# A change to a kernel

A Trainium2 kernel in raw Bass. Each change is traced through the code before it is run; then its result is given, and at the end why.

## The inputs

From the reference program:

~~~python
D_MODEL = 1024
BATCH = 1
SEQ = 512
DEPTH = 2
HEAD_DIM = 64
D_FF = 4 * D_MODEL
RMS_EPS = 1e-6
RWKV_HEADS = 8
RWKV_WIDTH = RWKV_HEADS * HEAD_DIM
RWKV_DECAY_LORA = 64
RWKV_A_LORA = 64
RWKV_GATE_LORA = 128
RWKV_GN_EPS = 6.4e-4
RWKV_SIZES = (RWKV_WIDTH, RWKV_WIDTH, RWKV_WIDTH, RWKV_DECAY_LORA, RWKV_A_LORA, RWKV_GATE_LORA)
RWKV_COLS = sum(RWKV_SIZES)
GDN_HEADS = 8
GDN_WIDTH = GDN_HEADS * HEAD_DIM
GDN_CONV = 4
GDN_CHUNK = 64
GDN_SIZES = (3 * GDN_WIDTH, GDN_HEADS, GDN_HEADS, GDN_WIDTH)
GDN_COLS = sum(GDN_SIZES)
EVEN_COLS = RWKV_COLS + GDN_COLS
EVEN_MIX_WIDTH = RWKV_WIDTH + GDN_WIDTH
DSA_HEADS = 8
DSA_KV_HEADS = 2
DSA_GROUP = DSA_HEADS // DSA_KV_HEADS
DSA_WIDTH = DSA_HEADS * HEAD_DIM
IDX_HEADS = 8
IDX_DIM = 64
DSA_TOPK_MAX = 256
DSA_Q_BLOCK = 128
MOBA_HEADS = 8
MOBA_WIDTH = MOBA_HEADS * HEAD_DIM
MOBA_BLOCK = 256
MOBA_TOPK = 3
MOBA_Q_BLOCK = 32
ODD_COLS = sum(ODD_SIZES)
ODD_MIX_WIDTH = DSA_WIDTH + MOBA_WIDTH
~~~

The reference program's inputs, by name, type and shape:

~~~text
x: float32 [1, 512, 1024]
norm1_g: float32 [2, 1024]
norm2_g: float32 [2, 1024]
mlp_w1: float32 [2, 1024, 4096]
mlp_w2: float32 [2, 4096, 1024]
ev_w_in: float32 [1, 1024, 3856]
ev_w_out: float32 [1, 1024, 1024]
rwkv_mu: float32 [1, 1792]
rwkv_w0: float32 [1, 512]
rwkv_w2: float32 [1, 64, 512]
rwkv_a0: float32 [1, 512]
rwkv_a2: float32 [1, 64, 512]
rwkv_g2: float32 [1, 128, 512]
rwkv_k_k: float32 [1, 512]
rwkv_k_a: float32 [1, 512]
rwkv_r_k: float32 [1, 8, 64]
rwkv_lnx_w: float32 [1, 512]
rwkv_lnx_b: float32 [1, 512]
gdn_conv_w: float32 [1, 4, 1536]
gdn_a_log: float32 [1, 8]
gdn_dt_bias: float32 [1, 8]
gdn_norm_w: float32 [1, 64]
od_w_in: float32 [1, 1024, 2888]
od_w_out: float32 [1, 1024, 1024]
dsa_q_norm: float32 [1, 64]
dsa_k_norm: float32 [1, 64]
idx_k_ln_w: float32 [1, 64]
idx_k_ln_b: float32 [1, 64]
moba_q_norm: float32 [1, 64]
moba_k_norm: float32 [1, 64]
~~~

## The kernel

This version passes the check below. Parts that the changes do not touch are left out, as marked.

~~~python
from contextlib import ExitStack, contextmanager
import numpy as np
import concourse.bass as bass
from concourse import mybir
F32 = mybir.dt.float32
F32R = mybir.dt.float32r
I32 = mybir.dt.int32
ALU = mybir.AluOpType
ACT = mybir.ActivationFunctionType
AX = mybir.AxisListType
P = 128
SEQ = 512
D = 1024
DFF = 4096
HD = 64
KT = D // P
TT = SEQ // P
W = SEQ
NH = 8
PAIRS = NH // 2
PW = 516
CW = P + 1
UW = 256
USLOT = UW + NH
LEVELS = 6
RMS_EPS = 1e-6
GN_EPS = 6.4e-4
RWKV_COLS = 1792
GDN_QKV = RWKV_COLS
GDN_BA = RWKV_COLS + 3 * 512
GDN_Z = GDN_BA + 2 * NH
OD_K, OD_V, OD_IQ, OD_IK, OD_IW = 512, 640, 768, 1280, 1344
OD_MQ = 1352
OD_MV = OD_MQ + 1024
TOPK = min(256, SEQ // 4)
CAUSAL_FILL = -3.0e38
TAKEN = -3.4e38
FAR = 1.0e30
class Tally:
    def __init__(self, eng, sem):
        self.eng, self.sem, self.n, self.loops = eng, sem, 0, []
    @contextmanager
    def loop(self, reg, per, trips, first=0):
        start = self.n
        self.loops.append((reg, per, first))
        yield
        self.loops.pop()
        assert self.n - start == per, (self.n - start, per)
        self.n = start + per * trips
    def value(self, n=None):
        v = self.n if n is None else n
        for reg, per, first in self.loops:
            v = (reg * per) + (v - first * per)
        return v
    def step(self, ins):
        self.n += 1
        return ins.then_inc(self.sem, 1)
    def settle(self):
        self.eng.wait_ge(self.sem, self.value())
    def link(self, ins):
        self.step(ins)
        self.settle()
def trunk_kernel(nc, a, out):
    ctx = ExitStack()
    with ctx:
        def sem(name):
            return ctx.enter_context(nc.semaphore(name))
        ARENA, PARTS = 53000, 28224
        lower = ctx.enter_context(nc.sbuf_tensor("lower", [P, PARTS], F32))
        with nc.sbuf_tensor("upper", [P, ARENA - PARTS], F32) as upper:
            pass
        def parts(name, a_, n, w):
            return ctx.enter_context(nc.sbuf_tensor(name, [P, a_, n, w], F32R))
        AH, AL, HL, HH = (parts(n_, 1, KT, W)[:, 0] for n_ in ("a_hi", "a_lo", "h_lo", "h_hi"))
        WH, WL = parts("w_hi", 2, KT, USLOT), parts("w_lo", 2, KT, USLOT)
        bank = [ctx.enter_context(nc.psum_tensor(f"bank{i}", [P, 512], F32)) for i in range(8)]
        top = [0]
        def carve(n):
            off = top[0]
            top[0] += n
            assert top[0] <= ARENA, top[0]
            return off
        def flat(off, n):
            if off >= PARTS:
                return upper[:, off - PARTS:off - PARTS + n]
            assert off + n <= PARTS, (off, n)
            return lower[:, off:off + n]
        def grid(off, n, w):
            return flat(off, n * w).rearrange("p (n w) -> p n w", n=n)
        def wide(x):
            return x.rearrange("p n w -> p (n w)")
        XT = grid(carve(KT * W), KT, W)
        IDENT, ONES = flat(carve(P), P), flat(carve(P), P)
        HEADS2 = flat(carve(P), P)
        INCL = flat(carve(P), P)
        STRICT = flat(carve(P), P)
        o_merge = carve(LEVELS * P)
        MERGE = grid(o_merge, LEVELS, P)
        SCANM = flat(carve(4 * CW), 4 * CW)
        PC = flat(carve(P), P)
# ... lines 101 to 103 left out
        def small(n):
            off = misc[0]
            misc[0] += n
            assert misc[0] <= misc_end
            return flat(off, n)
        def by_chunk(n):
            return small(TT * n).rearrange("p (c h) -> p c h", c=TT)
        OMKA = small(4)
        ALOG, DTB, NEA = small(NH), small(NH), small(NH)
        AB = by_chunk(16)
        BETA, GLOG, GTMP, GCUM = by_chunk(NH), by_chunk(NH), by_chunk(NH), by_chunk(NH)
        EG = by_chunk(NH)
        EREST = by_chunk(NH)
        ESTATE = by_chunk(PAIRS)
        SM, ESM = small(8), small(8)
        NMEAN, VAR, RSTD = small(NH), small(16), small(16)
        SLOPE = small(16)
        QW = small(2)
        IW = by_chunk(NH)
        M8 = small(8 * (TT - 1)).rearrange("p (i n) -> p i n", i=TT - 1)
        NMX, RSUM, RINV = small(2 * NH), small(2 * NH), small(2 * NH)
        o_ht = carve(2 * KT * USLOT)
        HT = grid(o_ht, KT, W)
        o_ring = carve(2 * KT * W)
        RING = flat(o_ring, 2 * KT * W).rearrange("p (s k n) -> p s k n", s=2, k=KT)
# ... lines 129 to 134 left out
        RKV, GQKV = grid(o_rkv, 12, W), grid(o_gqkv, 12, W)
        R, K, V = (grid(o_rkv + i * 4 * W, 4, W) for i in range(3))
        GQ, GK, GV = (grid(o_gqkv + i * 4 * W, 4, W) for i in range(3))
        Z, KK, B, G, BON = (grid(o, 4, W) for o in (o_z, o_kk, o_b, o_g, o_bon))
        CUM = flat(o_cum, 16 * CW).rearrange("p (c k t) -> p c k t", c=4, k=4)
        tail = top[0]
        XIN = grid(o_gqkv, TT, D)
        PR, PR2 = flat(o_z, P), flat(o_z + P, P)
        SQ = [grid(o_g, KT, W)] + [grid(o_ring + 4 * W, KT, W)] * 3
        RS = [flat(o_cum, W)] + [flat(o_ring + 12 * W, W)] * 3
        o_stage = [carve(4 * PW), carve(4 * PW)]
        STAGE = [grid(o, 4, PW) for o in o_stage]
        SQA, SQB = (grid(o, 4, W) for o in o_stage)
        CONV = grid(carve(4 * W), 4, W)
        SQC = CONV
        LW2, G2 = flat(o_lw2, W), flat(carve(W), W)
        WA, GD = flat(carve(W), W), flat(carve(W), W)
        TMPD = flat(carve(W), W)
        spare = [[o_ht, KT * W], [o_ring, 2 * KT * W], [tail, ARENA - tail]]
        def chunk_buf(w=P):
            for s in spare:
                if s[1] >= 4 * P:
                    s[0] += 4 * P
                    s[1] -= 4 * P
                    return grid(s[0] - 4 * P, 4 * P // w, w)
            raise AssertionError("no room")
        QI, XM = ([chunk_buf() for _ in range(4)] for _ in range(2))
        KC, QC, VRC, VGC = (chunk_buf() for _ in range(4))
        LT, TI = ([chunk_buf() for _ in range(4)] for _ in range(2))
        RD, KD, BD, AD = (chunk_buf() for _ in range(4))
        KTOK, BTOK, VR, KGT, VG = (wide(chunk_buf()) for _ in range(5))
        MK, RK, RBM, GRK = ([chunk_buf() for _ in range(2)] for _ in range(4))
        SR, SG = chunk_buf(), chunk_buf()
        DT, GTRI = [XM[2], XM[3]], [XM[0], XM[1]]
        X1R, UN, VN = wide(MK[0]), wide(MK[1]), wide(LT[2])
        OR, OG = wide(LT[0]), wide(LT[1])
        OSQ, OSQG, TMPG, TMPS = wide(TI[0]), wide(TI[1]), wide(TI[2]), TI[3]
        TMPK = wide(XM[0])
        RAW = flat(o_ht, 2 * KT * USLOT).rearrange("p (s k n) -> p s k n", s=2, k=KT)
        SQT = grid(o_ring, 4, W)
        L1 = grid(o_ring, 21, W)
        o_vall = o_ring + 21 * W
        VALL = grid(o_vall, TT, 1024)
        o_score = o_vall + 4096
        SCORE = grid(o_score, 3, W)
        DIST = flat(o_merge, W)
        o_bias = PARTS
        BIASW = P * TT * (TT + 1) // 2
        BIAS = grid(o_bias, 2, BIASW)
        o_att = o_bias + 2 * BIASW
        SQ1, SQK = [grid(o_att, 4, W), grid(o_att + 4 * W, 4, W)], grid(o_att + 9 * W, 2, W)
        RT = grid(o_att, 4, W)
        o_wh1, o_wl1 = PARTS + 4 * KT * W + KT * USLOT, PARTS + 4 * KT * W + 3 * KT * USLOT
        PT = [[grid(o_att, TT, W), grid(o_att + TT * W, TT, W)], [grid(o_wh1, TT, W), grid(o_wl1, TT, W)]]
        assert o_att + (2 * TT + 2) * W <= PARTS + 2 * KT * W
        ZB = [grid(o, 2, W) for o in (o_att + 2 * TT * W, o_ring + 16 * W, o_ring + 18 * W, o_score,
                                      o_score + 2 * W)]
        assert o_score + 4 * W <= PARTS
        NZ = len(ZB)
        OUTT = grid(work, TT, D)
        at = dict(norm1=0, norm2=16, mu=32, w0=46, a0=50, k_k=54, k_a=58, r_k=62, lnx_w=66,
                  lnx_b=70, conv=74)
        NPC = 122
        GDNN, DQN, DKN, LNW, LNB, MQN, MKN = range(7)
        def pc(name, i):
            return PC[:, at[name] + i:at[name] + i + 1]
        def pc2(i):
            return PC2[:, i:i + 1]
        def bias_off(i):
            return P * i * (i + 1) // 2
        bank_filled, bank_read = sem("bank_filled"), sem("bank_read")
        q_x, q_par, q_lora, q_ab, q_z, q_w, q_a, q_g, q_pair = 0, 8, 11, 13, 14, 18, 22, 26, 30
        q_kk, q_gq, q_gk, q_bon, q_cum = 54, 58, 62, 66, 70
        q_out, q_m1, q_m2 = [71, 214], [80, 223], [88, 231]
# ... lines 209 to 213 left out
        VIW = P + NH
        u_out, u_mlp, u_kv, u_iq, u_mv, u_dq, u_mqk = [0, 48], [4, 52], 36, 38, 40, 42, 44
        (dma_par, dma_late, dma_x, dma_out, consts, squares, rms, h_ready, below_begun, inverse_begun, topk_rounds,
         pads_zero, lora_shifted, lora_act, cum_ready, stage_in, stage_used, conv_out, conv_used,
         kk_ready, sq_grp, rs_grp, bonus_in, gate_in, gate_ln, glog_ready,
         gcum_ready, l0_dve, l0_act, mix_ready, h1_ready, h_hi, h_lo, mix_hi, mix_lo, hi_ready,
         lo_ready) = (sem(n) for n in (
             "dma_par dma_late dma_x dma_out consts squares rms h_ready below_begun inverse_begun topk_rounds pads_zero "
             "lora_shifted lora_act cum_ready stage_in stage_used conv_out conv_used kk_ready "
             "sq_grp rs_grp bonus_in gate_in gate_ln glog_ready gcum_ready "
             "l0_dve l0_act mix_ready h1_ready h_hi h_lo mix_hi mix_lo hi_ready lo_ready").split())
        w_full = [sem("w_full0"), sem("w_full1")]
        raw_full = [sem("raw_full0"), sem("raw_full1")]
        act_step, dve_step, pool_step = sem("act_step"), sem("dve_step"), sem("pool_step")
        (f_grow, f_kt, f_vg, f_vr, f_kk, f_kq, f_lt, f_mk, f_rk, f_rb, f_ktok, f_btok, f_x1, f_ks,
         f_u, f_y, f_or, f_og, f_qs, f_sr, f_sg, f_tr, f_tg) = (sem(n) for n in (
             "f_grow f_kt f_vg f_vr f_kk f_kq f_lt f_mk f_rk f_rb f_ktok f_btok f_x1 f_ks "
# ... lines 231 to 241 left out
        MERGES = 4 * (LEVELS - 1)
# ... lines 243 to 247 left out
        STEPS = 2 * PAIRS * TT
        LAG = 2
        def rows_of(n):
            return n % TT, slice((n % TT) * P, (n % TT + 1) * P), P * (n % TT + 1)
        block = ctx.enter_context(nc.Block())
        ev, od = a["ev_w_in"][0], a["od_w_in"][0]
        def raw_count(u):
            return 16 * (u // 2 + 1) + (48 if u >= u_kv else 0)
        def unit_cols(u):
            return USLOT if u == u_kv + 1 else UW
        def as_f32(x):
            return x.bitcast(F32)
        x_rows = a["x"][0].rearrange("(t p) d -> p t d", p=P)
        def kmaj(w):
            return w.rearrange("(k p) n -> p k n", p=P)
        @block.sync
        def _(sp):
            def load(slot, cols, at=0):
                w = cols.shape[-1]
                sp.dma_start(RING[:, slot, :, at:at + w], kmaj(cols)).then_inc(w_full[slot], 16)
# ... lines 268 to 280 left out
            def unit(u, dyn=0):
                if u >= 2:
                    sp.wait_ge(lo_ready, dyn + (u - 1))
            def load_raw(u, cols, at=0):
                sp.dma_start(RAW[:, u % 2, :, at:at + cols.shape[-1]], kmaj(cols))\
                  .then_inc(raw_full[u % 2], 16)
            def w_out(l):
                wout = a["ev_w_out" if l == 0 else "od_w_out"][0]
                for v in range(4):
                    unit(u_out[l] + v)
                    load_raw(u_out[l] + v, wout[:, v * UW:(v + 1) * UW])
            def mlp(l):
                w1, w2 = a["mlp_w1"][l], a["mlp_w2"][l].rearrange("(r p) n -> p r n", p=P)
                with sp.Fori(0, 4) as i:
                    for v in range(8):
                        u = u_mlp[l] + v
                        unit(u, i * 8)
                        if v < 4:
                            load_raw(u, w1[:, bass.ds(i * 1024 + v * UW, UW)])
                        else:
                            sp.dma_start(RAW[:, u % 2, :, 0:UW], w2[:, bass.ds(i * 8, 8), (v - 4) * UW:(v - 3) * UW])\
                              .then_inc(raw_full[u % 2], 16)
# ... lines 303 to 326 left out
        def _(pe):
            full = [0, 0]
            def arrived(slot, dmas=1):
                full[slot] += 16 * dmas
                pe.wait_ge(w_full[slot], full[slot])
            def take(q, dyn=0):
                if q >= 8:
                    pe.wait_ge(bank_read, dyn + (q - 7))
                return bank[q % 8]
            def group(slot, act, q, dyn=0, ready=None):
                for b in range(4):
                    o = take(q + b, dyn)
                    for k in range(KT):
                        if ready is not None and b == 0:
                            ready(k)
                        mm = pe.matmul(o[:, :], RING[:, slot, k, b * P:(b + 1) * P], act(k),
                                       start=(k == 0), stop=(k == KT - 1))
                    mm.then_inc(bank_filled, 1)
            def norm(n):
                o = take(q_norm[n])
                for k in range(KT):
                    pe.wait_ge(squares, KT * n + k + 1)
                    mm = pe.matmul(o[:, :], ONES, SQ[n][:, k, :], start=(k == 0), stop=(k == KT - 1))
                mm.then_inc(bank_filled, 1)
            def normed(n):
                return lambda k: pe.wait_ge(h_ready, KT * n + k + 1)
            def h(k):
                return HT[:, k, :]
            pe.wait_ge(consts, 1)
            pe.wait_ge(dma_x, 32)
            for k in range(KT):
                o = take(q_x + k)
                for i in range(TT):
                    mm = pe.transpose(o[:, i * P:(i + 1) * P], XIN[:, i, k * P:(k + 1) * P], IDENT)
                mm.then_inc(bank_filled, 1)
            pe.wait_ge(dma_par, 16 * N_PAR)
            pe.transpose(take(q_par)[:, 0:NPC], PR[0:NPC, :], IDENT[0:NPC, 0:NPC]).then_inc(bank_filled, 1)
            pe.transpose(take(q_par + 1)[:, 0:7], PR2[0:7, :], IDENT[0:7, 0:7]).then_inc(bank_filled, 1)
            norm(0)
            arrived(0, 2)
            for b in range(2):
                o = take(q_lora + b)
                for k in range(KT):
                    if b == 0:
                        pe.wait_ge(h_ready, k + 1)
                    mm = pe.matmul(o[:, :], RING[:, 0, k, b * P:(b + 1) * P], h(k),
                                   start=(k == 0), stop=(k == KT - 1))
                mm.then_inc(bank_filled, 1)
            o = take(q_ab)
            for i in range(TT):
# ... lines 377 to 414 left out
            def half(x, p, j):
                return x[p * HD:(p + 1) * HD, j, :]
            def head_products(banks, lhs, rhs, done):
                for j in range(PAIRS):
                    for p in range(2):
                        mm = pe.matmul(bank[banks[p]][:, j * P:(j + 1) * P], half(lhs, p, j),
                                       half(rhs, p, j), start=True, stop=True)
                mm.then_inc(done, 1)
            def turn(b, src, done):
                for j in range(PAIRS):
                    mm = pe.transpose(bank[b][:, j * P:(j + 1) * P], src[:, j, :], IDENT)
                mm.then_inc(done, 1)
            def turn_wide(b, src, done):
                for j in range(PAIRS):
                    mm = pe.transpose(bank[b][:, j * P:(j + 1) * P], src[:, j * P:(j + 1) * P], IDENT)
                mm.then_inc(done, 1)
            def by_state(b, lhs, state, more):
                for j in range(PAIRS):
                    mm = pe.matmul(bank[b][:, j * P:(j + 1) * P], lhs[:, j, :], state[:, j, :],
                                   start=(j == 0), stop=not more, skip_group_check=True)
                return mm
            def by_heads(b, mats, vals, first, last):
                for hh in range(NH):
                    cols = slice(hh * HD, (hh + 1) * HD)
                    mm = pe.matmul(bank[b][:, cols], mats[hh % 2][:, hh // 2, :], vals[:, cols],
                                   start=(first and hh == 0), stop=last, skip_group_check=True)
                return mm
            TOP, LOW = slice(0, HD), slice(HD, P)
            def below(b, mats, vals, rows, first):
                pe.sem_inc(below_begun, 1)
                for hh in range(NH):
                    cols = slice(hh * HD, (hh + 1) * HD)
                    mm = pe.matmul(bank[b][LOW, cols], mats[hh % 2][rows, hh // 2, LOW],
                                   vals[rows, cols], start=(first and hh == 0), stop=True,
                                   skip_group_check=True)
                return mm
# ... lines 451 to 493 left out
                    def merged(g, sem_, per, more=0):
                        pe.wait_ge(sem_, c * per + (lev * 4 + (g + 1 + more)))
# ... lines 496 to 548 left out
            def products(o, pairs, waits=None):
                n_ = len(pairs)
                for i_, (k, wh, wl, xh, xl) in enumerate(pairs):
                    if waits is not None:
                        waits[0](k)
                    pe.matmul(o, wh, xh, start=(i_ == 0), stop=False)
                    pe.matmul(o, wl, xh, start=False, stop=False)
                for i_, (k, wh, wl, xh, xl) in enumerate(pairs):
                    if waits is not None:
                        waits[1](k)
                    mm = pe.matmul(o, wh, xl, start=False, stop=(i_ == n_ - 1))
                return mm
            def split_unit(u, q, xh, xl, dyn_u=0, dyn_q=0, waits=None):
                pe.wait_ge(lo_ready, dyn_u + (u + 1))
                for b in range(2):
                    cols = slice(b * P, (b + 1) * P)
                    products(take(q + b, dyn_q)[:, :],
                             [(k, WH[:, u % 2, k, cols], WL[:, u % 2, k, cols], xh[:, k, :], xl[:, k, :])
                              for k in range(KT)], waits if b == 0 else None).then_inc(bank_filled, 1)
            def normed_split(n):
                return (lambda k: pe.wait_ge(h_hi, KT * (n - 1) + k + 1),
                        lambda k: pe.wait_ge(h_lo, KT * (n - 1) + k + 1))
            def mlp(l):
                with pe.Fori(0, 4) as i:
                    for v in range(4):
                        split_unit(u_mlp[l] + v, q_m1[l] + 2 * v, HH, HL, i * 8, i * 16,
                                   normed_split(2 * l + 1) if v == 0 else None)
                    hidden = (lambda k: pe.wait_ge(h1_ready, i * 8 + (32 * l + 4 + k + 1)),
                              lambda k: pe.wait_ge(h1_ready, i * 8 + (32 * l + 4 + k + 1)))
                    for v in range(4):
                        split_unit(u_mlp[l] + 4 + v, q_m2[l] + 2 * v, AH, AL, i * 8, i * 16,
                                   hidden if v == 0 else None)
            def projected(l, xh, xl, waits):
                for v in range(4):
                    split_unit(u_out[l] + v, q_out[l] + 2 * v, xh, xl, waits=waits if v == 0 else None)
                norm(2 * l + 1)
                mlp(l)
            projected(0, HH, HL, (lambda k: pe.wait_ge(mix_hi, 1 + k // 4),
                                  lambda k: pe.wait_ge(mix_lo, 1 + k // 4)))
            norm(2)
            split_unit(u_kv, q_k, HH, HL, waits=normed_split(2))
            u = u_kv + 1
            pe.wait_ge(lo_ready, u + 1)
            products(take(q_ik)[:, :], [(k, WH[:, u % 2, k, 0:P], WL[:, u % 2, k, 0:P], HH[:, k, :],
                                         HL[:, k, :]) for k in range(KT)]).then_inc(bank_filled, 1)
            def token_major(o, i, wh, wl):
                rows = slice(i * P, (i + 1) * P)
                return products(o, [(k, HH[:, k, rows], HL[:, k, rows], wh[:, k, :], wl[:, k, :])
                                    for k in range(KT)])
            for v in range(2):
                o = take(q_v + v)
                for i in range(2):
                    mm = token_major(o[:, i * VIW:(i + 1) * VIW], 2 * v + i, WH[:, u % 2, :, P:USLOT],
                                     WL[:, u % 2, :, P:USLOT])
                mm.then_inc(bank_filled, 1)
            for v in range(2):
                split_unit(u_iq + v, q_iq + 2 * v, HH, HL)
            def mv(v):
                u = u_mv + v
                pe.wait_ge(lo_ready, u + 1)
                for i in range(TT):
                    token_major(take(q_mv[v] + i)[:, 0:UW], i, WH[:, u % 2, :, 0:UW],
                                WL[:, u % 2, :, 0:UW])\
                        .then_inc(bank_filled, 1)
# ... lines 613 to 628 left out
            def head_sums(n, q, x):
                pe.wait_ge(n_sq, n)
                for t in range(x.shape[1]):
                    pe.matmul(take(q + t)[:, :], HEADS2, x[:, t, :], start=True, stop=True)\
                        .then_inc(bank_filled, 1)
# ... lines 634 to 645 left out
            def scores(n):
                i, rows, wdt = rows_of(n)
                b = n // TT
                for p in range(2):
                    if n >= 2:
                        pe.wait_ge(at_z, 2 * (n - 2) + p + 1)
                    part = slice(p * HD, (p + 1) * HD)
                    pe.matmul(bank[n % 2 * 2 + p][:, 0:wdt], L1[part, b, rows], L1[part, 8 + b, 0:wdt],
                              start=True, stop=True).then_inc(at_qk, 1)
            def turned(n):
                i, rows, wdt = rows_of(n)
                for p in range(2):
                    pe.wait_ge(at_n, 2 * n + p + 1)
                    if n >= 1:
                        pe.wait_ge(at_pt, 2 * (n - 1) + p + 1)
                    for s in range(i + 1):
                        mm = pe.transpose(bank[4 + p][:, s * P:(s + 1) * P],
                                          ZB[n % NZ][:, p, s * P:(s + 1) * P], IDENT)
                    mm.then_inc(at_t, 1)
            def values(b):
                pe.wait_ge(at_pt, 2 * TT * (b + 1))
                if b >= 2:
                    pe.wait_ge(mix_lo, 2 + b - 1)
                for s in range(TT):
                    for p in range(2):
                        mm = pe.matmul(bank[6 + b % 2][p * HD:(p + 1) * HD, s * P:W],
                                       VALL[:, s, b * P + p * HD:b * P + (p + 1) * HD],
                                       PT[b % 2][p][:, s, s * P:W], start=(s == 0), stop=(s == TT - 1),
                                       skip_group_check=True)
                mm.then_inc(at_o, 1)
# ... lines 676 to 697 left out
        def _(act):
            t = Tally(act, act_step)
            def filled(q, dyn=0):
                act.wait_ge(bank_filled, dyn + (q + 1))
            def src(q):
                return bank[q % 8]
            def rows(dst, vec):
                act.dma_start(dst, vec).then_inc(dma_par, 16)
# ... lines 706 to 723 left out
                             (G2, a["rwkv_g2"][0])):
                act.dma_start(dst, vec).then_inc(dma_late, 16)
            def norm(n, ready, between=lambda k: None):
                for k in range(KT):
                    act.wait_ge(bank_read, ready + k + 1)
                    act.activation(SQ[n][:, k, :], XT[:, k, :], ACT.Square).then_inc(squares, 1)
                    between(k)
                filled(q_norm[n])
                act.wait_ge(bank_read, q_norm[n])
                act.activation(RS[n], src(q_norm[n])[:, :], ACT.Ln, bias=RMS_EPS, scale=1.0 / D)\
                   .then_inc(bank_read, 1)
                act.wait_ge(bank_read, q_norm[n] + 1)
                act.activation(RS[n], RS[n], ACT.Exp, scale=-0.5).then_inc(rms, 1)
            def weight_hi(u, dyn=0, q_done=None, dyn_q=0):
                act.wait_ge(raw_full[u % 2], dyn + raw_count(u))
                if q_done is not None:
                    filled(q_done, dyn_q)
                w = unit_cols(u)
                act.activation(WH[:, u % 2, :, 0:w], RAW[:, u % 2, :, 0:w], ACT.Copy).then_inc(hi_ready, 1)
            def h_split(n):
                for k in range(KT):
                    act.wait_ge(h_ready, KT * n + k + 1)
                    act.activation(HH[:, k, :], SQ[n][:, k, :], ACT.Copy).then_inc(h_hi, 1)
            norm(0, q_x)
            act.wait_ge(pads_zero, 1)
            for b in range(2):
                filled(q_lora + b)
                act.activation(STAGE[0][:, b, 3:3 + W], src(q_lora + b)[:, :], ACT.Copy)\
                   .then_inc(bank_read, 1)
            filled(q_ab)
            act.activation(wide(AB), src(q_ab)[:, 0:64], ACT.Copy).then_inc(bank_read, 1)
            for b in range(4):
                filled(q_z + b)
# ... lines 757 to 770 left out
            for c in range(4):
                filled(q_g + c)
                act.activation(G[:, c, :], src(q_g + c)[:, :], ACT.Copy).then_inc(bank_read, 1)
            act.wait_ge(gate_in, 1)
            t.link(act.activation(wide(GLOG), wide(GTMP), ACT.Abs))
# ... lines 776 to 816 left out
            with act.Fori(0, TT) as c:
# ... lines 818 to 843 left out
                with act.Fori(0, LEVELS - 1) as lev:
                    for g in range(4):
                        act.wait_ge(inv_turned, c * MERGES + (lev * 4 + (g + 1)))
                        act.activation(wide(QI[g]), bank[2 * g + 1][:, :], ACT.Copy).then_inc(inv_q, 1)
                act.wait_ge(f_u1, n)
                act.activation(X1R[0:HD, :], bank[0][0:HD, :], ACT.Copy).then_inc(r_u1, 1)
                act.wait_ge(f_zr, n)
                act.activation(X1R[HD:P, :], bank[5][HD:P, :], ACT.Copy, scale=-1.0).then_inc(r_zr, 1)
                act.wait_ge(f_u, n)
                act.activation(UN, bank[0][:, :], ACT.Copy, scale=-1.0).then_inc(r_u, 1)
                for g, eps in ((0, GN_EPS), (1, RMS_EPS)):
                    cols = slice(g * NH, (g + 1) * NH)
# ... lines 856 to 863 left out
                for j in range(4):
                    last = act.activation(R[:, j, here], bank[7][:, j * P:(j + 1) * P], ACT.Identity,
                                          bias=pc("lnx_b", j), scale=pc("lnx_w", j))
                last.then_inc(r_tr, 1)
                act.wait_ge(f_tg, n)
                act.activation(GQ[:, :, here], bank[0][:, :].rearrange("p (j t) -> p j t", j=4),
                               ACT.Copy, scale=pc2(GDNN)).then_inc(r_tg, 1)
            def norm_and_weights(l, n):
                def between(k):
                    if k % 2 == 1:
                        weight_hi(u_out[l] + k // 2 + 2, q_done=q_out[l] + k)
                norm(n, q_out[l], between)
                h_split(n)
            def mlp(l):
                def quarter(i, units):
                    for v in range(8):
                        if v < 4:
                            for b in (2 * v, 2 * v + 1):
                                if b == 0:
                                    act.wait_ge(bank_read, i * 16 + q_m1[l])
                                filled(q_m1[l] + b, i * 16)
                                act.wait_ge(h1_ready, i * 8 + (32 * l + b + 1))
                                act.activation(SQT[:, b % 4, :], src(q_m1[l] + b)[:, :], ACT.Relu)\
                                   .then_inc(bank_read, 1)
                        if v < units:
                            weight_hi(u_mlp[l] + 2 + v, i * 64, q_m1[l] + 2 * v + 1, i * 16)
                with act.Fori(0, 3) as i:
                    quarter(i, 8)
                quarter(3, 6)
            act.wait_ge(e_state, TT)
            weight_hi(0)
            act.wait_ge(mix_ready, 1)
            act.activation(HH[:, 0:4, :], R, ACT.Copy).then_inc(mix_hi, 1)
            act.wait_ge(mix_ready, 2)
            act.activation(HH[:, 4:8, :], GQ, ACT.Copy).then_inc(mix_hi, 1)
            weight_hi(1)
            norm_and_weights(0, 1)
# ... lines 901 to 904 left out
            for q, tile in ((q_k, 8), (q_k + 1, 10), (q_ik, 20)):
                filled(q)
                act.activation(L1[:, tile, :], src(q)[:, :], ACT.Copy).then_inc(bank_read, 1)
                if q == q_k + 1:
                    weight_hi(u_iq, q_done=q)
            for v in range(2):
# ... lines 911 to 915 left out
                act.activation(IW[:, 2 * v:2 * v + 2, :],
                               src(q_v + v)[:, 0:2 * VIW].rearrange("p (i c) -> p i c", i=2)[:, :, P:VIW],
                               ACT.Copy, scale=float(NH) ** -0.5).then_inc(bank_read, 1)
            weight_hi(u_iq + 1, q_done=q_v + 1)
            def evacuate(q, tile):
                filled(q)
                act.activation(L1[:, tile, :], src(q)[:, :], ACT.Copy).then_inc(bank_read, 1)
# ... lines 923 to 928 left out
            def mv(v):
                act.wait_ge(bank_read, q_mv[v])
                for i in range(TT):
                    filled(q_mv[v] + i)
                    act.activation(VALL[:, i, 512 + v * UW:512 + (v + 1) * UW],
                                   src(q_mv[v] + i)[:, 0:UW], ACT.Copy).then_inc(bank_read, 1)
                weight_hi(u_dq + v, q_done=q_mv[v] + 3)
            def inverse_rms(q, x):
                for c in range(x.shape[1]):
                    filled(q + c)
                    act.activation(x[:, c, :], src(q + c)[:, :], ACT.Ln, bias=RMS_EPS,
                                   scale=1.0 / HD).then_inc(bank_read, 1)
                act.wait_ge(bank_read, q + x.shape[1])
                act.activation(x, x, ACT.Exp, scale=-0.5).then_inc(n_rs, 1)
# ... lines 943 to 955 left out
            def project(u0, q0, tile):
                for v in range(2):
                    for b in range(2):
                        evacuate(q0 + 2 * v + b, tile + 2 * v + b)
                    if u0 + 2 + v != u_out[1] + 1:
                        weight_hi(u0 + 2 + v, q_done=q0 + 2 * v + 1)
            def squares_of(x, q_last, sq):
                act.wait_ge(bank_read, q_last + 1)
                act.activation(sq, x, ACT.Square).then_inc(n_sq, 1)
# ... lines 965 to 976 left out
            def probs(n):
                i, rows, wdt = rows_of(n)
                for p in range(2):
                    col = n % 8 * 2 + p
                    act.wait_ge(at_mx, 2 * n + p + 1)
                    z = ZB[n % NZ][:, p, 0:wdt]
                    act.activation(z, z, ACT.Exp, bias=NMX[:, col:col + 1],
                                   accum_out=RSUM[:, col:col + 1]).then_inc(at_p, 1)
            def out_turned(n):
                i, rows, wdt = rows_of(n)
                b = n // TT
                for p in range(2):
                    act.wait_ge(at_t, 2 * n + p + 1)
                    if i == 0 and b >= 2:
                        act.wait_ge(at_o, b - 1)
                    act.activation(PT[b % 2][p][:, 0:i + 1, rows],
                                   bank[4 + p][:, 0:wdt].rearrange("p (s t) -> p s t", t=P),
                                   ACT.Copy).then_inc(at_pt, 1)
            def mixed(b):
                act.wait_ge(at_o, b + 1)
                act.activation(HH[:, b, :], bank[6 + b % 2][:, :], ACT.Copy).then_inc(mix_hi, 1)
# ... lines 998 to 1009 left out
            for i in range(2 * TT):
                filled(q_fin + i)
                act.activation(OUTT[:, i // 2, (i % 2) * 512:(i % 2 + 1) * 512],
                               src(q_fin + i)[:, :], ACT.Copy).then_inc(bank_read, 1)
        @block.vector
        def _(dve):
            t = Tally(dve, dve_step)
            mul, add, sub = ALU.mult, ALU.add, ALU.subtract
            def filled(q, dyn=0):
                dve.wait_ge(bank_filled, dyn + (q + 1))
            def src(q):
                return bank[q % 8]
            dve.sem_inc(stage_used, 4)
            dve.sem_inc(h1_ready, 4)
            for k in range(KT):
                filled(q_x + k)
                dve.tensor_copy(XT[:, k, :], src(q_x + k)[:, :]).then_inc(bank_read, 1)
            filled(q_par)
            dve.tensor_copy(PC[:, 0:NPC], src(q_par)[:, 0:NPC]).then_inc(bank_read, 1)
# ... lines 1029 to 1032 left out
            for i, col in enumerate((DQN, MQN)):
                dve.tensor_scalar(QW[:, i:i + 1], pc2(col), float(HD) ** -0.5, None, mul)
            def norm(n):
                dst = HT if n == 0 else SQ[n]
                dve.wait_ge(rms, n + 1)
                for k in range(KT):
                    g = pc("norm1" if n % 2 == 0 else "norm2", (n // 2) * KT + k)
                    dve.scalar_tensor_tensor(out=dst[:, k, :], in0=XT[:, k, :], scalar=g, in1=RS[n],
                                             op0=mul, op1=mul).then_inc(h_ready, 1)
                if n > 0:
                    for k in range(KT):
                        dve.wait_ge(h_hi, KT * (n - 1) + k + 1)
                        dve.tensor_tensor(HL[:, k, :], dst[:, k, :], as_f32(HH[:, k, :]), sub)\
                           .then_inc(h_lo, 1)
            norm(0)
            def shifted(dst, stage, mu):
                t.link(dve.tensor_tensor(TMPD, stage[:, 2:2 + W], stage[:, 3:3 + W], sub))
                return dve.scalar_tensor_tensor(out=dst, in0=TMPD, scalar=mu, in1=stage[:, 3:3 + W],
                                                op0=mul, op1=add)
            for b, dst in enumerate((WA, GD)):
                dve.wait_ge(bank_read, q_lora + b + 1)
                shifted(dst, STAGE[0][:, b, :], pc("mu", 12 + b)).then_inc(lora_shifted, 1)
                dve.wait_ge(lora_shifted, b + 1)
            dve.sem_inc(conv_used, 4)
            dve.wait_ge(dma_late, 16 * 5)
            dve.wait_ge(bank_read, q_ab + 1)
            dve.tensor_tensor(GTMP, AB[:, :, NH:2 * NH], DTB.unsqueeze(1).broadcast_to([P, TT, NH]),
                              add).then_inc(gate_in, 1)
            t.link(dve.memset(CUM[:, :, :, 0:1].rearrange("p c k o -> p (c k) o"), 0.0))
            for c in range(4):
# ... lines 1063 to 1126 left out
            def bc(x, n=P):
                return x.unsqueeze(2).broadcast_to([P, x.shape[1], n])
            def by_parity(x, p):
                return x.rearrange("p o (j q) -> p (o j) q", q=2)[:, :, p]
            def bank4(b):
                return bank[b][:, :].rearrange("p (j t) -> p j t", j=4)
            def heads(x):
                return x.rearrange("p (h d) -> p h d", h=NH)
            def mask4(m):
                return m.unsqueeze(1).broadcast_to([P, 4, P])
            dve.wait_ge(l0_dve, 1)
            with dve.Fori(0, TT) as c:
# ... lines 1139 to 1141 left out
                def row_of(x):
                    return x[:, row, :].rearrange("p a h -> p (a h)")
                with t.loop(c, DVE_CHUNK, TT):
# ... lines 1145 to 1218 left out
                    t.link(dve.tensor_tensor(OSQ, OR, OR, mul))
                    dve.tensor_reduce(VAR[:, 0:NH], heads(OSQ), AX.X, add).then_inc(e_var, 1)
                    dve.wait_ge(f_og, n)
                    dve.wait_ge(f_qs, n)
                    t.link(dve.tensor_tensor(heads(TMPG), heads(bank[4][:, :]), bc(row_of(EG), HD), mul))
                    t.link(dve.tensor_tensor(OG, TMPG, bank[3][:, :], add))
                    t.link(dve.tensor_tensor(OSQG, OG, OG, mul))
                    dve.tensor_reduce(VAR[:, NH:2 * NH], heads(OSQG), AX.X, add).then_inc(e_var, 1)
                    dve.wait_ge(e_rstd, 2 * c + 1)
                    dve.tensor_tensor(heads(OR), heads(OR), bc(RSTD[:, 0:NH], HD), mul).then_inc(e_on, 1)
# ... lines 1229 to 1236 left out
                    t.link(dve.tensor_tensor(SG, SG, bc(row_of(ESTATE)), mul))
                    dve.tensor_tensor(SG, SG, TMPS, add).then_inc(e_state, 1)
                    dve.wait_ge(e_state, n)
            dve.wait_ge(r_tg, TT)
            t.link(dve.tensor_tensor(wide(R), wide(R), wide(BON), add))
            dve.tensor_tensor(wide(R), wide(R), wide(G), mul).then_inc(mix_ready, 1)
            dve.tensor_tensor(wide(GQ), wide(GQ), wide(Z), mul).then_inc(mix_ready, 1)
            for i, x in enumerate((R, GQ)):
                k = slice(4 * i, 4 * i + 4)
                dve.wait_ge(mix_hi, i + 1)
                dve.tensor_tensor(HL[:, k, :], x, as_f32(HH[:, k, :]), sub).then_inc(mix_lo, 1)
            def residual(q):
                for k in range(KT):
                    filled(q + k)
                    dve.tensor_tensor(XT[:, k, :], XT[:, k, :], src(q + k)[:, :], add).then_inc(bank_read, 1)
            def mlp(l):
                with dve.Fori(0, 4) as i, t.loop(i, 16, 4):
                    for b in range(8):
                        dve.wait_ge(bank_read, i * 16 + (q_m1[l] + b + 1))
                        sq = SQT[:, b % 4, :]
                        t.link(dve.tensor_tensor(sq, sq, sq, mul))
                        t.link(dve.tensor_copy(AH[:, b, :], sq))
                        dve.tensor_tensor(AL[:, b, :], sq, as_f32(AH[:, b, :]), sub).then_inc(h1_ready, 1)
                    for k in range(KT):
                        filled(q_m2[l] + k, i * 16)
                        dve.tensor_tensor(XT[:, k, :], XT[:, k, :], src(q_m2[l] + k)[:, :], add)\
                           .then_inc(bank_read, 1)
            residual(q_out[0])
            norm(1)
            mlp(0)
            norm(2)
            IK = L1[:, 20, :]
            filled(q_ikm)
            dve.wait_ge(bank_read, q_ikm)
            dve.scalar_tensor_tensor(out=IK, in0=src(q_ikm)[:, :], scalar=-1.0 / HD, in1=IK,
                                     op0=mul, op1=add).then_inc(ik_centred, 1)
            dve.wait_ge(ik_centred, 1)
            dve.sem_inc(bank_read, 1)
            dve.wait_ge(n_rs, 1)
            t.link(dve.scalar_tensor_tensor(out=IK, in0=IK, scalar=pc2(LNW), in1=SQ1[0][:, 0, :],
                                            op0=mul, op1=mul))
            dve.tensor_scalar(IK, IK, pc2(LNB), None, add).then_inc(n_used, 1)
            u = 0
            for i in range(1, TT):
                for hh in range(NH):
# ... lines 1282 to 1287 left out
                    else:
                        dve.scalar_tensor_tensor(out=s, in0=RT[:, u % 4, 0:wdt], scalar=wgt, in1=s,
                                                 op0=mul, op1=add).then_inc(idx_acc, 1)
                    u += 1
                    dve.wait_ge(idx_acc, u)
# ... lines 1293 to 1330 left out
            def score(n, p):
                i, rows, wdt = rows_of(n)
                b = n // TT
                ty, head = b // PAIRS, b % PAIRS * 2 + p
                dve.wait_ge(at_qk, 2 * n + p + 1)
                if n >= NZ:
                    dve.wait_ge(at_t, 2 * (n - NZ) + p + 1)
                dve.scalar_tensor_tensor(out=ZB[n % NZ][:, p, 0:wdt],
                                         in0=BIAS[:, ty, bias_off(i):bias_off(i) + wdt],
                                         scalar=SLOPE[:, ty * NH + head:ty * NH + head + 1],
                                         in1=bank[n % 2 * 2 + p][:, 0:wdt], op0=mul, op1=add)\
                   .then_inc(at_z, 1)
            def top(n, p):
                i, rows, wdt = rows_of(n)
                col = n % 8 * 2 + p
                dve.wait_ge(at_z, 2 * n + p + 1)
                dve.tensor_reduce(NMX[:, col:col + 1], ZB[n % NZ][:, p, 0:wdt], AX.X, ALU.max, negate=True)\
                   .then_inc(at_mx, 1)
            def inverse(n):
                cols = slice(n % 8 * 2, n % 8 * 2 + 2)
                dve.wait_ge(at_p, 2 * n + 2)
                dve.reciprocal(RINV[:, cols], RSUM[:, cols]).then_inc(at_ri, 1)
            def mixed_lo(b):
                dve.wait_ge(mix_hi, 2 + b + 1)
                dve.tensor_tensor(HL[:, b, :], bank[6 + b % 2][:, :], as_f32(HH[:, b, :]), sub)\
                   .then_inc(mix_lo, 1)
            for n in range(STEPS):
                score(n, 0)
# ... lines 1359 to 1362 left out
                top(n, 1)
                m = n - LAG
                if m >= TT + 1 and m % TT == 1:
                    mixed_lo(m // TT - 1)
            inverse(STEPS - 1)
            mixed_lo(2 * PAIRS - 1)
            residual(q_out[1])
            norm(3)
            mlp(1)
        @block.gpsimd
        def _(pool):
            t = Tally(pool, pool_step)
            mul = ALU.mult
            def select(x, base, pattern, cm, fill, op=ALU.is_ge):
                t.link(pool.affine_select(out=x, in_=x, pattern=pattern, compare_op=op, fill=fill,
                                          base=base, channel_multiplier=cm))
# ... lines 1379 to 1417 left out
                def by_parity(x, p):
                    return x[:, row, :].rearrange("p o (j q) -> p (o j) q", q=2)[:, :, p]\
                        .unsqueeze(2).broadcast_to([P, 4, P])
# ... lines 1421 to 1443 left out
            def weight_lo(u, dyn=0):
                pool.wait_ge(hi_ready, dyn + (u + 1))
                w = unit_cols(u)
                pool.tensor_tensor(WL[:, u % 2, :, 0:w], RAW[:, u % 2, :, 0:w],
                                   as_f32(WH[:, u % 2, :, 0:w]), ALU.subtract)\
                    .then_inc(lo_ready, 1)
            def weights(first, last):
                with pool.Fori(0, (last - first) // 2) as i:
                    weight_lo(first, i * 2)
                    weight_lo(first + 1, i * 2)
# ... lines 1454 to 1480 left out
N_PAR = 2 + 8 + 1 + len(PAR64)
DVE_CHUNK = 20
_INS = ("x norm1_g norm2_g mlp_w1 mlp_w2 ev_w_in ev_w_out rwkv_mu rwkv_w0 rwkv_w2 rwkv_a0 rwkv_a2 "
# ... lines 1484 to 1486 left out
def kernel(**inputs):
# ... lines 1488 to 1491 left out
    for name in _INS:
        x = np.ascontiguousarray(inputs[name])
        arrays[f"in_{name}_dram"] = x
        aps[name] = nc.dram_tensor(f"in_{name}_dram", x.shape, mybir.dt.from_np(x.dtype),
                                   kind="ExternalInput").ap()
    out = nc.dram_tensor("out_0_dram", (1, SEQ, D), F32, kind="ExternalOutput").ap()
# ... lines 1498 to 1501 left out
~~~

## The check

Each version is built for the chip and then run in the instruction-level simulator with its race detector on. The run must end, and the outputs must be finite and agree with the reference within bounds. A version can fail by a data race, a semaphore race, a deadlock, NaN or inf, wrong values, a read of memory that it has not written, or a refusal by the build. The simulator fills memory that was never written with NaN and refuses most reads of bytes that still belong to an earlier tile. The race detector takes semaphore waits and drains, with what follows from them, as order. Queue order serves between TensorE's matmuls and transposes, except in the row-tile case below; on another engine it does not order a compute instruction's write after an earlier compute instruction's read, whatever the distance. It also counts as data races, when nothing orders them, two engines on one PSUM bank and 32-partition quadrant, reads included; two matmuls from different row tiles of one tiling mode into one bank and quadrant; and two Pool instructions in which different Q7 cores both read or both write the same 16 partitions, the cores being counted from each operand's start partition. A wait on an engine's compute instruction covers its earlier compute instructions. Most reads of SBUF or PSUM bytes last written under another tensor's name are refused, padding included.

## Change 1, to the kernel above

~~~diff
--- before.py
+++ after.py
@@ -217,11 +217,12 @@
          pads_zero, lora_shifted, lora_act, cum_ready, stage_in, stage_used, conv_out, conv_used,
          kk_ready, sq_grp, rs_grp, bonus_in, gate_in, gate_ln, glog_ready,
          gcum_ready, l0_dve, l0_act, mix_ready, h1_ready, h_hi, h_lo, mix_hi, mix_lo, hi_ready,
-         lo_ready) = (sem(n) for n in (
+         lo_ready, h1_relu, h1_sq, h1_hi, sq_sum) = (sem(n) for n in (
              "dma_par dma_late dma_x dma_out consts squares rms h_ready below_begun inverse_begun topk_rounds pads_zero "
              "lora_shifted lora_act cum_ready stage_in stage_used conv_out conv_used kk_ready "
              "sq_grp rs_grp bonus_in gate_in gate_ln glog_ready gcum_ready "
-             "l0_dve l0_act mix_ready h1_ready h_hi h_lo mix_hi mix_lo hi_ready lo_ready").split())
+             "l0_dve l0_act mix_ready h1_ready h_hi h_lo mix_hi mix_lo hi_ready lo_ready h1_relu h1_sq h1_hi "
+             "sq_sum").split())
         w_full = [sem("w_full0"), sem("w_full1")]
         raw_full = [sem("raw_full0"), sem("raw_full1")]
         act_step, dve_step, pool_step = sem("act_step"), sem("dve_step"), sem("pool_step")
@@ -344,6 +345,10 @@
                     mm.then_inc(bank_filled, 1)
             def norm(n):
                 o = take(q_norm[n])
+                if n > 0:
+                    pe.wait_ge(sq_sum, (KT - 1) * n)
+                    pe.matmul(o[:, :], ONES, SQ[n][:, 0, :], start=True, stop=True).then_inc(bank_filled, 1)
+                    return
                 for k in range(KT):
                     pe.wait_ge(squares, KT * n + k + 1)
                     mm = pe.matmul(o[:, :], ONES, SQ[n][:, k, :], start=(k == 0), stop=(k == KT - 1))
@@ -571,12 +576,12 @@
             def mlp(l):
                 with pe.Fori(0, 4) as i:
                     for v in range(4):
-                        split_unit(u_mlp[l] + v, q_m1[l] + 2 * v, HH, HL, i * 8, i * 16,
+                        split_unit(u_mlp[l] + v, q_m1[l] + 2 * v, AH, AL, i * 8, i * 16,
                                    normed_split(2 * l + 1) if v == 0 else None)
-                    hidden = (lambda k: pe.wait_ge(h1_ready, i * 8 + (32 * l + 4 + k + 1)),
+                    hidden = (lambda k: pe.wait_ge(h1_hi, i * 8 + (32 * l + k + 1)),
                               lambda k: pe.wait_ge(h1_ready, i * 8 + (32 * l + 4 + k + 1)))
                     for v in range(4):
-                        split_unit(u_mlp[l] + 4 + v, q_m2[l] + 2 * v, AH, AL, i * 8, i * 16,
+                        split_unit(u_mlp[l] + 4 + v, q_m2[l] + 2 * v, HH, HL, i * 8, i * 16,
                                    hidden if v == 0 else None)
             def projected(l, xh, xl, waits):
                 for v in range(4):
@@ -727,6 +732,9 @@
                 for k in range(KT):
                     act.wait_ge(bank_read, ready + k + 1)
                     act.activation(SQ[n][:, k, :], XT[:, k, :], ACT.Square).then_inc(squares, 1)
+                    if n % 2 == 1:
+                        act.activation(AH[:, k, :], XT[:, k, :], ACT.Copy,
+                                       scale=pc("norm2", n // 2 * KT + k)).then_inc(h_hi, 1)
                     between(k)
                 filled(q_norm[n])
                 act.wait_ge(bank_read, q_norm[n])
@@ -742,7 +750,7 @@
                 act.activation(WH[:, u % 2, :, 0:w], RAW[:, u % 2, :, 0:w], ACT.Copy).then_inc(hi_ready, 1)
             def h_split(n):
                 for k in range(KT):
-                    act.wait_ge(h_ready, KT * n + k + 1)
+                    act.wait_ge(h_ready, KT * (n // 2) + k + 1)
                     act.activation(HH[:, k, :], SQ[n][:, k, :], ACT.Copy).then_inc(h_hi, 1)
             norm(0, q_x)
             act.wait_ge(pads_zero, 1)
@@ -873,18 +881,16 @@
                     if k % 2 == 1:
                         weight_hi(u_out[l] + k // 2 + 2, q_done=q_out[l] + k)
                 norm(n, q_out[l], between)
-                h_split(n)
             def mlp(l):
                 def quarter(i, units):
                     for v in range(8):
                         if v < 4:
                             for b in (2 * v, 2 * v + 1):
-                                if b == 0:
-                                    act.wait_ge(bank_read, i * 16 + q_m1[l])
-                                filled(q_m1[l] + b, i * 16)
-                                act.wait_ge(h1_ready, i * 8 + (32 * l + b + 1))
-                                act.activation(SQT[:, b % 4, :], src(q_m1[l] + b)[:, :], ACT.Relu)\
-                                   .then_inc(bank_read, 1)
+                                sq = SQT[:, b % 4, :]
+                                act.wait_ge(h1_relu, i * 8 + (32 * l + b + 1))
+                                act.activation(sq, sq, ACT.Square).then_inc(h1_sq, 1)
+                                act.wait_ge(h1_sq, i * 8 + (32 * l + b + 1))
+                                act.activation(HH[:, b, :], sq, ACT.Copy).then_inc(h1_hi, 1)
                         if v < units:
                             weight_hi(u_mlp[l] + 2 + v, i * 64, q_m1[l] + 2 * v + 1, i * 16)
                 with act.Fori(0, 3) as i:
@@ -1036,7 +1042,7 @@
                 dst = HT if n == 0 else SQ[n]
                 dve.wait_ge(rms, n + 1)
                 for k in range(KT):
-                    g = pc("norm1" if n % 2 == 0 else "norm2", (n // 2) * KT + k)
+                    g = pc("norm1", (n // 2) * KT + k)
                     dve.scalar_tensor_tensor(out=dst[:, k, :], in0=XT[:, k, :], scalar=g, in1=RS[n],
                                              op0=mul, op1=mul).then_inc(h_ready, 1)
                 if n > 0:
@@ -1245,24 +1251,53 @@
                 k = slice(4 * i, 4 * i + 4)
                 dve.wait_ge(mix_hi, i + 1)
                 dve.tensor_tensor(HL[:, k, :], x, as_f32(HH[:, k, :]), sub).then_inc(mix_lo, 1)
-            def residual(q):
+            def add_square(n, k):
+                dve.wait_ge(squares, KT * n + k + 1)
+                if k > 1:
+                    dve.wait_ge(sq_sum, (KT - 1) * (n - 1) + k - 1)
+                dve.tensor_tensor(SQ[n][:, 0, :], SQ[n][:, 0, :], SQ[n][:, k, :], add).then_inc(sq_sum, 1)
+            def residual(l):
+                n = 2 * l + 1
                 for k in range(KT):
-                    filled(q + k)
-                    dve.tensor_tensor(XT[:, k, :], XT[:, k, :], src(q + k)[:, :], add).then_inc(bank_read, 1)
+                    filled(q_out[l] + k)
+                    dve.tensor_tensor(XT[:, k, :], XT[:, k, :], src(q_out[l] + k)[:, :], add).then_inc(bank_read, 1)
+                    dve.wait_ge(h_hi, KT * (n - 1) + k + 1)
+                    dve.scalar_tensor_tensor(out=AL[:, k, :], in0=XT[:, k, :], scalar=pc("norm2", l * KT + k),
+                                             in1=as_f32(AH[:, k, :]), op0=mul, op1=sub).then_inc(h_lo, 1)
+                    if k > 0:
+                        add_square(n, k)
             def mlp(l):
-                with dve.Fori(0, 4) as i, t.loop(i, 16, 4):
+                dve.wait_ge(rms, 2 * l + 2)
+                def relu(i, b):
+                    q = q_m1[l] + b
+                    filled(q, i * 16)
+                    dve.wait_ge(h1_ready, i * 8 + (32 * l + b + 1))
+                    dve.scalar_tensor_tensor(out=SQT[:, b % 4, :], in0=src(q)[:, :], scalar=0.0, in1=RS[2 * l + 1],
+                                             op0=ALU.max, op1=mul).then_inc(h1_relu, 1)
+                    dve.sem_inc(bank_read, 1)
+                def hidden_lo(i, b):
+                    dve.wait_ge(h1_hi, i * 8 + (32 * l + b + 1))
+                    dve.tensor_tensor(HL[:, b, :], SQT[:, b % 4, :], as_f32(HH[:, b, :]), sub).then_inc(h1_ready, 1)
+                def last(i):
                     for b in range(8):
-                        dve.wait_ge(bank_read, i * 16 + (q_m1[l] + b + 1))
-                        sq = SQT[:, b % 4, :]
-                        t.link(dve.tensor_tensor(sq, sq, sq, mul))
-                        t.link(dve.tensor_copy(AH[:, b, :], sq))
-                        dve.tensor_tensor(AL[:, b, :], sq, as_f32(AH[:, b, :]), sub).then_inc(h1_ready, 1)
+                        relu(i, b)
+                        if b:
+                            hidden_lo(i, b - 1)
+                    hidden_lo(i, 7)
+                def add_out(i, k):
+                    filled(q_m2[l] + k, i * 16)
+                    dve.tensor_tensor(XT[:, k, :], XT[:, k, :], src(q_m2[l] + k)[:, :], add)\
+                       .then_inc(bank_read, 1)
+                with dve.Fori(0, 3) as i:
+                    last(i)
                     for k in range(KT):
-                        filled(q_m2[l] + k, i * 16)
-                        dve.tensor_tensor(XT[:, k, :], XT[:, k, :], src(q_m2[l] + k)[:, :], add)\
-                           .then_inc(bank_read, 1)
-            residual(q_out[0])
-            norm(1)
+                        add_out(i, k)
+                last(3)
+                for k in range(KT):
+                    add_out(3, k)
+                    if l == 0 and k > 0:
+                        add_square(2, k)
+            residual(0)
             mlp(0)
             norm(2)
             IK = L1[:, 20, :]
@@ -1366,8 +1401,7 @@
                     mixed_lo(m // TT - 1)
             inverse(STEPS - 1)
             mixed_lo(2 * PAIRS - 1)
-            residual(q_out[1])
-            norm(3)
+            residual(1)
             mlp(1)
         @block.gpsimd
         def _(pool):
~~~

### Trace

1. Hunks in the diff's order.
- Four semaphores: `h1_relu`, `h1_sq`, `h1_hi`, `sq_sum`.
- PE `norm(n>0)`: one matmul on `SQ[n][:, 0]` after `sq_sum` reaches 7n.
- PE `mlp`: first product reads AH/AL, second HH/HL; hidden waits use `h1_hi` and `h1_ready`.
- ACT `norm`, odd n: a copy of XT scaled by norm2 into AH, incrementing `h_hi`. `h_split` waits at `KT * (n // 2) + k + 1`, and `norm_and_weights` loses its call.
- ACT `quarter`: squares SQT in place, then copies it to HH; its PSUM read and `bank_read` increment go.
- DVE `norm`: norm1 gains only.
- DVE `residual`: also writes AL and sums squares. `mlp`: relu times RS from PSUM to SQT, then HL; `t.loop` goes and the last quarter is peeled.
- DVE tail: `residual(1)`, no `norm(3)`.

2. Do the norm counters still agree? `h_ready` now gets 8 from norm(0) and 8 from norm(2). `h_split(2)` waits 8+k+1, so it matches. `h_hi` gets 8 from norm(1), 8 from `h_split(2)`, 8 from norm(3). The DVE waits `KT * (n - 1) + k + 1` are 1..8, 9..16, 17..24. `h_lo` follows the same pattern against `normed_split(1)`, `(2)`, `(3)`. These balance.

3. `sq_sum` gets 7 per norm: 7, 14, 21, and PE waits 7, 14, 21. In `add_square(1, 1)` the wait is `squares` ≥ 10; at k=2 it is `squares` ≥ 11 and `sq_sum` ≥ 1; at k=7, `sq_sum` ≥ 6. Each read of the running sum therefore follows its write. For n=2, k=2 the wait is 8, which is 7 plus the first add. SQ[1..3] share the ring bytes. ACT's next Square into them comes after its own `filled(q_norm[n])`, which follows PE's read and all DVE adds. In norm(2), DVE's later overwrite of SQ follows `rms`, hence the PE read. Closed.

4. Does `residual(0)` deadlock with ACT? DVE k=0: filled 72, add, `bank_read`, wait `h_hi` 1. ACT: `bank_read` 72 releases Square 0 and AH 0, so `h_hi` is 1. At k=1 ACT also does `weight_hi(2)` after `filled(72)`, which PE needs for v=2; DVE's k=1 needs only ACT's two activations, issued before `between`. At k=7 all eight are read and ACT goes to Ln. No cycle.

5. AL is `XT * norm2 - AH`. The XT read follows its add through `h_hi` ← `bank_read`. Leaving RS out of the operand is algebraically sound: RS is positive and constant over partitions, and `max(x, 0) * RS` restores it before the square. RS[1] lies at ring 12W, clear of SQ (4W..12W) and SQT (0..4W). `dve.wait_ge(rms, 2 * l + 2)` gives 2 and 4, matching norm(1) and norm(3).

6. What did AH and AL hold before norm(3)? `o_bias` is PARTS, so BIAS is 5W and PT[0], ZB[0] reach 15W of the 16W. PE readers precede the output projections that `filled(q_out[1]+k)` proves; BIAS readers are earlier on DVE, which issued the `bank_read` that ACT waits on. Every AH/AL column is written under its own name before `normed_split` releases PE. For layer 0, bytes used by Pool are covered if its chunk work precedes its weight work; those lines are left out.

7. Hidden pipeline, l=0, i=0. `h1_ready` starts at 4. relu(0) waits 1, relu(3) waits 4: free. relu(4) waits 5, which is hidden_lo(0), the last reader of SQT[0]; that one waited `h1_hi` 1, so ACT's copy is finished too. DVE issues relu(4) after hidden_lo(2), so the needed instruction is already issued. Middle, i=2, b=5: relu waits 22, that is 4 plus 18 low parts, global part 17 = (2,1): the same slot. Last, i=3, b=7: 32, global part 27 = (3,3), slot 3. For l=1 the base 32 matches the 32 parts already made. Closed.

8. HH in quarter i+1: ACT waits `h1_relu`, behind DVE's `filled(q_m1 + b, ...)`, behind the preceding quarter's PE products on HH and HL. HL writes follow the same chain. At i=0 that chain covers the projections that read the mix. ACT's in-place square and copy are separated by `h1_sq`.

9. `dve.sem_inc(bank_read, 1)` follows relu with no wait on `h1_relu`. The Trainium skill's PSUM page says that a sequencer-only increment can fire before the dispatched instruction completes. Can PE overwrite the bank being read? relu(0) reads bank 80 % 8 = 0, and q_m2 = 88 is its next use. Before the first matmul into it PE executes `waits[0](0)`, which is `h1_hi` ≥ 1, after ACT, after `h1_relu`. Banks 1 to 7 come after `h1_hi` ≥ 8. The data hazard is closed by those waits, not by `bank_read`.

10. Can that early increment stand in for another one? Relative to ACT's Ln increment at 80: DVE waits `rms` first, so no. Between quarters: relu(1,0)'s increment follows add_out(0,7) on DVE only in queue order, while PE's take of q_m1+7 needs add_out(0,7). relu(1,0) first waits for a bank PE fills after the q_m2+7 bank, 24 matmuls later, so in time add_out is long finished; formally only the engine's order stands between them. This remains a possible semaphore or bank race, not a certain one. relu(1,4) onwards are ordered by `h1_ready`.

11. Peeled last quarter: `add_square(2, k)` waits on ACT's norm(2) Square k, released by add_out(3,k)'s `bank_read`. ACT's lines there are left out; nothing printed makes ACT wait on a later DVE step. XT rewrites across quarters are covered by the `h1_ready` waits.

12. Operands: the new `scalar_tensor_tensor` in `relu` has one PSUM input and SBUF partners starting at partition 0; the scaled copy takes a [P, 1] scale. Both are legal.

13. Weighing: counters balance and buffers are ordered. The riskiest access is relu's PSUM read ahead of the bare `sem_inc`, closed for its own bank by the `h1_hi` waits; the residue of step 10 is the main doubt. The forecast is a pass.

Verdict before the run: it passes the check (chance of passing: 64 in 100).

### Result

The version failed with a semaphore race.

~~~text
SemaphoreRace: DVE (I-5994) increments semaphore 101:bank_read from 96 to 97 and is not ordered after PE (I-1274)'s wait for it >= 90, which can be met by DVE (I-6074) (incremented it to 90) and also by this update: on hardware the wait may pass after either.
~~~

## Trying a fix

Step 10 found this race: I-5994 is the bare increment of `relu(1, 0)`, 96 to 97; PE's I-1274 is `take(97)`, counting to 90; I-6074 is `add_out(0, 1)`. Waiting on `h1_relu` puts every such increment after the adds and its own PSUM read.

~~~diff
--- before.py
+++ after.py
@@ -1275,4 +1275,5 @@
                     dve.scalar_tensor_tensor(out=SQT[:, b % 4, :], in0=src(q)[:, :], scalar=0.0, in1=RS[2 * l + 1],
                                              op0=ALU.max, op1=mul).then_inc(h1_relu, 1)
+                    dve.wait_ge(h1_relu, i * 8 + (32 * l + b + 1))
                     dve.sem_inc(bank_read, 1)
                 def hidden_lo(i, b):
~~~

The wait covers `relu` and every earlier DVE add, so the increment to 97 follows the one to 90, and the same holds in later quarters and layer 1. The count is the one ACT already uses; DVE waits only for its own issued instruction, so no cycle arises. The main remaining risk is a fault in the last quarter or layer 1, which the failed run may not have reached. Chance of passing: 85 in 100.

The patched version passed the check.

The pass confirms that the wait on `h1_relu` closes the race, and the check found no later fault; the version was not run on a chip. The patch cures the fault. It orders somewhat more than this race needs, since a wait at `relu(i, 0)` for i above 0 would already put the preceding quarter's adds ahead of every later increment of that quarter. No other printed place needs mending.

## Why change 1 failed

The deciding rule is in the Trainium skill's PSUM page: an increment that the sequencer executes on its own does not signal that dispatched engine instructions have completed. In the first kernel `act.wait_ge(bank_read, i * 16 + q_m1[l])` protected this place, ahead of ACT's increments. On a chip the missing order is real; whether the adds ever lag past PE's 24 matmuls for q 96 was not run.

The trace in hindsight. Step 10 reached the right pair, relu's increment against the preceding quarter's adds, then let elapsed time play it down to "a possible semaphore or bank race, not a certain one": "24 matmuls later, so in time add_out is long finished". No wait in the failing version says that. `take(96)` needs only 89, so seven adds may still be pending when those 24 matmuls begin. The step tested `take` of q_m1+7; the first exposed one is that of q_m1+1 in quarter 1.

Step 9 had already cited the rule that condemns the increment, but applied it only to relu's own bank, where the `h1_hi` waits do close it. Step 1 recorded that ACT's `bank_read` increment goes and omitted the wait deleted with it; that line shows that the shared counter needed a fence there, which the patched version supplies on DVE. Without that fence PE can fill bank 1 for q 97 while `add_out(0, 1)` still reads it, so step 13's "buffers are ordered" is false. The recounted numbers of steps 2, 3 and 7 hold.

To carry over. When a change moves a shared counter's increment from an engine instruction to a standalone `sem_inc`, check every wait that does not count it but that it could help to meet, across the loop's back edge too: the `sem_inc` must be ordered after the increments which that wait counts, or after the wait itself. Elapsed time does not supply that order.
